# A change to a kernel

A Trainium2 kernel in raw Bass. Each change is traced through the code before it is run; then its result is given, and at the end why.

## The inputs

From the reference program:

~~~python
D_MODEL = 1024
BATCH = 1
SEQ = 256
DEPTH = 2
BRANCH_W = 512
N_BRANCH = 3
CONV_K = 3
POOL_WINDOWS = (2, 4, 8, 16)
N_POOL_GROUPS = 4
POOL_GROUP_W = BRANCH_W // N_POOL_GROUPS
N_HEADS = 8
N_KV_HEADS = 2
HEAD_DIM = 64
KV_W = N_KV_HEADS * HEAD_DIM
WINDOW = 128
BLOCK = 128
ROPE_THETA = 10000.0
NEG_INF = -1e30
D_FF = 3584
N_EXPERTS = 8
TOP_K = 2
D_FF_EXPERT = 1792
PLE_DIM = 256
EPS = 1e-6
OFF_CONV_C = BRANCH_W
OFF_CONV_U = 2 * BRANCH_W
OFF_POOL = 3 * BRANCH_W
OFF_Q = OFF_POOL + BRANCH_W
OFF_K = OFF_Q + N_HEADS * HEAD_DIM
OFF_V = OFF_K + KV_W
OFF_GATE = OFF_V + KV_W
D_IN = OFF_GATE + N_BRANCH * D_MODEL
kernel_name = 'hybrid_conv_pool_swa_moe_trunk'
_drawn_inputs = setup_inputs
def setup_inputs(seed: int = 0) -> dict:
    key = jax.random.key(seed)
    ks = jax.random.split(key, 24)
    def nrm(k, shape, scale):
        return jax.random.normal(k, shape, jnp.float32) * scale
    def gain(k, shape):
        return 1.0 + 0.01 * jax.random.normal(k, shape, jnp.float32)
    n_dense = (DEPTH + 1) // 2
    n_moe = DEPTH // 2
    return {
        'x': nrm(ks[0], (BATCH, SEQ, D_MODEL), 1.0),
        'p': nrm(ks[1], (DEPTH, BATCH, SEQ, PLE_DIM), 1.0),
        'positions': jnp.broadcast_to(jnp.arange(SEQ, dtype=jnp.int32), (BATCH, SEQ)),
        'norm_mix_g': gain(ks[2], (DEPTH, D_MODEL)),
        'w_in': nrm(ks[3], (DEPTH, D_MODEL, D_IN), D_MODEL ** -0.5),
        'conv_w': nrm(ks[4], (DEPTH, CONV_K, BRANCH_W), CONV_K ** -0.5),
        'pool_w': nrm(ks[5], (DEPTH, N_POOL_GROUPS, POOL_GROUP_W, POOL_GROUP_W), POOL_GROUP_W ** -0.5),
        'pool_scale': 1.0 + 0.1 * jax.random.normal(ks[6], (DEPTH, BRANCH_W), jnp.float32),
        'attn_sinks': nrm(ks[7], (DEPTH, N_HEADS), 1.0),
        'w_branch': nrm(ks[8], (DEPTH, N_BRANCH, BRANCH_W, D_MODEL), BRANCH_W ** -0.5),
        'w_out': nrm(ks[9], (DEPTH, D_MODEL, D_MODEL), D_MODEL ** -0.5),
        'norm_ffn_g': gain(ks[10], (DEPTH, D_MODEL)),
        'ffn_w_gu': nrm(ks[11], (n_dense, D_MODEL, 2 * D_FF), D_MODEL ** -0.5),
        'ffn_w_down': nrm(ks[12], (n_dense, D_FF, D_MODEL), D_FF ** -0.5),
        'moe_router': nrm(ks[13], (n_moe, D_MODEL, N_EXPERTS), D_MODEL ** -0.5),
        'moe_w_gu': nrm(ks[14], (n_moe, N_EXPERTS, D_MODEL, 2 * D_FF_EXPERT), D_MODEL ** -0.5),
        'moe_w_down': nrm(ks[15], (n_moe, N_EXPERTS, D_FF_EXPERT, D_MODEL), D_FF_EXPERT ** -0.5),
        'norm_ple_g': gain(ks[16], (DEPTH, D_MODEL)),
        'ple_w_proj': nrm(ks[17], (DEPTH, PLE_DIM, D_MODEL), PLE_DIM ** -0.5),
        'ple_w_gate': nrm(ks[18], (DEPTH, D_MODEL, D_MODEL), D_MODEL ** -0.5),
        'final_norm_g': gain(ks[19], (D_MODEL,)),
    }
def setup_inputs(seed=0):
    import zlib
    import numpy as np
    out = dict(_drawn_inputs(seed))
    spreads = {}
    factors = {'norm_mix_g': 2.716,
     'attn_sinks': 19.205,
     'norm_ffn_g': 13.046,
     'norm_ple_g': 200.0,
     'final_norm_g': 182.558,
     'p': 3.937,
     'ple_w_proj': 3.944,
     'ple_w_gate': 5.795}
    for name, (base, spread) in spreads.items():
        noise = np.random.default_rng([zlib.crc32(name.encode()), seed]).standard_normal(out[name].shape)
        drawn = base * np.exp(spread * noise) if base else spread * noise
        out[name] = __import__('jax').numpy.asarray(drawn.astype(out[name].dtype))
    for name, factor in factors.items():
        out[name] = (out[name] * factor).astype(out[name].dtype)
    return out
~~~

## The kernel

This version passes the check below. Parts that the changes do not touch are left out, as marked.

~~~python
from contextlib import ExitStack
import numpy as np
import concourse.bass as bass
from concourse import mybir
F32 = mybir.dt.float32
F32R = mybir.dt.float32r
I32 = mybir.dt.int32
U32 = mybir.dt.uint32
ALU = mybir.AluOpType
ACT = mybir.ActivationFunctionType
AX = mybir.AxisListType
P = 128
D = 1024
SEQ = 256
NB = SEQ // P
KD = D // P
DEPTH = 2
BW = 512
CH = BW // P
HEADS, KV_HEADS, HD = 8, 2, 64
HALF = HD // 2
D_FF = 3584
EXPERTS = 8
D_FFE = 1792
PLE = 256
EPS = 1e-6
NEG = -1e30
OFF_POOL, OFF_Q, OFF_K, OFF_GATE = 1536, 2048, 2560, 2816
RAW, SPLIT = 7, 3
TILE = 2048
BODY_F = 7
BODY_TILES = 3 * BODY_F
MIX, ATT, ATT_OUT = 2, 1, 11
PROJ_BANKS = (0, 2)
SCATTER_BANKS = (2, 0)
T_CHAN = 3
T_GATE = T_CHAN + 8
T_OUT = T_GATE + 18
FFN_BODIES = [D_FF // (256 * BODY_F), EXPERTS]
T_FFN = [T_OUT + 4, T_OUT + 5]
T_PROJ = [T_FFN[0] + BODY_TILES * FFN_BODIES[0], T_OUT + 4]
T_PLE = [T_PROJ[0] + 1, T_FFN[1] + BODY_TILES * FFN_BODIES[1]]
LAYER_T0 = [0, T_PLE[0] + 4]
N_TILES = LAYER_T0[1] + T_PLE[1] + 4
def swiglu_blocks(moe, kind, f):
    if moe:
        return (0,) if kind == "" else ()
    if f:
        return (0, 1) if kind == "" else ()
    return {"a": (), "b": (0,), "": (1,)}[kind]
# ... lines 51 to 72 left out
def turn_order(n):
    if n % 4 == 1:
        return [(b, half) for half in range(2) for b in range(NB)]
    return [(b, half) for b in range(NB) for half in range(2)]
def turn_bank(n, blk, half):
    return (6 + blk if half == 0 else 2 * blk) if n == 2 else (6, 4)[half] + blk
def trunk(nc, x, p, positions, norm_mix_g, w_in, conv_w, pool_w, pool_scale, attn_sinks, w_branch,
# ... lines 80 to 82 left out
    with ctx:
        def sb(name, shape, dt=F32):
            return ctx.enter_context(nc.sbuf_tensor(name, shape, dt))
        def sem(name):
            return ctx.enter_context(nc.semaphore(name))
        raw = sb("raw", [P, RAW, TILE])
        split = sb("split", [P, SPLIT, 2, TILE], F32R)
        X = sb("X", [P, NB, D])
        Y = sb("Y", [P, NB, D])
        M = sb("M", [P, NB, D])
# ... lines 93 to 125 left out
        ms = sb("ms", [P, NB, 2])
# ... lines 127 to 145 left out
        G = sb("G", [P, NB, P], F32R)
        GT = sb("GT", [P, SEQ], F32R)
# ... lines 148 to 165 left out
        ps = ctx.enter_context(nc.psum_tensor("ps", [P, 8, 512], F32))
# ... lines 167 to 176 left out
        ms_plus = sem("ms_plus")
        ms_ready, rstd_ready, y_ready = sem("ms_ready"), sem("rstd_ready"), sem("y_ready")
# ... lines 179 to 202 left out
        x_ffn = [sem(f"x_ffn{i}") for i in range(3)]
# ... lines 204 to 207 left out
        g_ready = [None] + [sem(f"g_ready{i}") for i in (1, 2)]
        route_done = [None] + [sem(f"route_done{i}") for i in (1, 2)]
        gT_ready = [None] + [sem(f"gT_ready{i}") for i in (1, 2)]
        ws_ready = [None] + [sem(f"ws_ready{i}") for i in (1, 2)]
        gathered = [None] + [sem(f"gathered{i}") for i in (1, 2)]
        xe_hi = [None] + [sem(f"xe_hi{i}") for i in (1, 2)]
        xe_lo = [None] + [sem(f"xe_lo{i}") for i in (1, 2)]
        ye_hi = [None] + [sem(f"ye_hi{i}") for i in (1, 2)]
        ye_lo = [None] + [sem(f"ye_lo{i}") for i in (1, 2)]
        scattered = [None] + [sem(f"scattered{i}") for i in (1, 2)]
        landed2 = [sem(f"landed2_{i}") for i in range(RAW)]
        hi_ready2, lo_ready2, tile_used2 = sem("hi_ready2"), sem("lo_ready2"), sem("tile_used2")
        stored = sem("stored")
        STREAMS = {1: (landed, hi_ready, lo_ready, tile_used),
                   2: (landed2, hi_ready2, lo_ready2, tile_used2)}
        def slot(t, s, n):
            return split[:, t % SPLIT, s, :].rearrange("p (k n) -> p k n", n=n)
        def raw_slot(t, n):
            return raw[:, t % RAW, :].rearrange("p (k n) -> p k n", n=n)
        def wait_product(eng, b, last, signal, n, t, i=0, per=0, stream=1):
            if b == last:
                eng.wait_ge(STREAMS[stream][3], t + 1 + i * per)
            else:
                eng.wait_ge(signal, n)
        def wait_half(eng, b, nh, signal, n0, t, i=0, per=0):
            if (b, nh) == (NB - 1, 1):
                eng.wait_ge(tile_used, t + 1 + i * per)
            else:
                eng.wait_ge(signal, n0 + 2 * b + nh + 1)
        def cols(nh):
            return slice(nh * 512, (nh + 1) * 512)
        def scores_of(u):
            return sc[:, :] if u % 3 == 2 else tmp[:, u % 3 * 512:(u % 3 + 1) * 512]
        def halves(a):
            return a.rearrange("p (h n) -> p h n", h=2)
        def two_banks(b0):
            return ps[:, b0:b0 + 2, :]
        block = ctx.enter_context(nc.Block())
        @block.sync
        def _(sp):
            def fetch(t, parts, i=0, per=0, stream=1):
                land, _, lo, _ = STREAMS[stream]
                if t >= RAW:
                    sp.wait_ge(lo, t - RAW + 1 + i * per)
                for dst, src in parts:
                    sp.dma_start(dst, src).then_inc(land[t % RAW], 32 // len(parts))
            def rows(w, k0, nk, c0, n):
                return w[k0 * P:(k0 + nk) * P, c0:c0 + n].rearrange("(k p) n -> p k n", p=P)
            def ffn(stream, t0, w_gu, w_down, d_ff, f0, i=0):
                j = 0
                for step, kind, f in body_schedule(False):
# ... lines 259 to 272 left out
                    j += 1
            def experts(stream, t0):
                with sp.Fori(0, EXPERTS) as e:
                    gu = moe_w_gu[0, bass.ds(e, 1)].rearrange("e k n -> (e k) n")
                    dn = moe_w_down[0, bass.ds(e, 1)].rearrange("e k n -> (e k) n")
                    ffn(stream, t0, gu, dn, D_FFE, 0, e)
            for b in range(NB):
                sp.dma_start(X[:, b, :], x[0, b * P:(b + 1) * P, :]).then_inc(x_in[b], 16)
            for l in range(DEPTH):
# ... lines 282 to 304 left out
                if l:
# ... lines 306 to 308 left out
                    with sp.If(more > 0):
# ... lines 310 to 312 left out
                        experts(2, BODY_TILES)
                        sp.wait_ge(lo_ready2, (EXPERTS + 1) * BODY_TILES)
                for i in range(4):
                    fetch(u + i, [(raw_slot(u + i, D), rows(ple_w_gate[l], 2 * i, 2, 0, D))])
# ... lines 317 to 323 left out
        def on_all(row):
            return row.broadcast_to([P, row.shape[-1]])
        @block.gpsimd
        def _(pool):
# ... lines 328 to 335 left out
            pool.iota(slot_row[:, :], pattern=[[1, P]], base=0, channel_multiplier=0,
                      allow_small_or_imprecise_dtypes=True).then_inc(consts, 1)
            pool.wait_ge(cstep, 3)
            pool.affine_select(out=ident[:, :], in_=ident[:, :], compare_op=ALU.not_equal, fill=1.0,
# ... lines 340 to 381 left out
                def chain(ins, n):
                    ins.then_inc(pool_step, 1)
                    pool.wait_ge(pool_step, n)
# ... lines 385 to 404 left out
            for l in range(DEPTH):
                for n in range(3):
                    if l and n == 2:
                        pool.wait_ge(logit_done, NB)
                        pool.memset(ye[:, :, :].bitcast(U32), 0).then_inc(ye_lo[1], 2)
                        pool.memset(GT[:, :].bitcast(U32), 0).then_inc(gT_ready[1], 1)
                    if n == 1:
# ... lines 412 to 419 left out
        def _(act):
            def split_hi(t, i=0, per=0, stream=1):
                land, hi, _, used = STREAMS[stream]
                visits = BODY_TILES // RAW if per else 0
                act.wait_ge(land[t % RAW], 32 * (t // RAW + 1) + i * (32 * visits))
                if t >= SPLIT:
                    act.wait_ge(used, t - SPLIT + 1 + i * per)
                act.activation(split[:, t % SPLIT, 0, :], raw[:, t % RAW, :], ACT.Copy).then_inc(hi, 1)
            def turn_hi(n, places=None):
                for at, (b, half) in enumerate(turn_order(n)):
                    if places is None or at in places:
                        act.wait_ge(turned, 4 * n + at + 1)
                        act.activation(hT[:, 0, 4 * half:4 * half + 4, b * P:(b + 1) * P],
                                       ps[:, turn_bank(n, b, half), :].rearrange("p (k n) -> p k n", k=4),
                                       ACT.Copy).then_inc(hT_hi, 1)
            def mean_square(b, nh, ready, count):
                act.wait_ge(ready, count)
                act.activation(Y[:, b, cols(nh)], X[:, b, cols(nh)], ACT.Square, scale=D ** -0.5,
                               accum_out=ms[:, b, nh:nh + 1]).then_inc(ms_ready, 1)
            def yn_hi_of(b):
                act.wait_ge(y_ready, 2 * (NB * 4 + b + 1))
                act.activation(yn[:, 0, b], Y[:, b, :], ACT.Copy).then_inc(yn_hi, 1)
            def proj_out_of(l, b):
                wait_half(act, b, 1, proj_done, 3 * l, LAYER_T0[l] + T_PROJ[l])
                act.activation(halves(M[:, b, :]), two_banks(PROJ_BANKS[b]), ACT.Copy
                               ).then_inc(proj_out, 1)
            def p_hi(l, bank):
                act.wait_ge(p_turned, l + 1)
                act.activation(pT[:, 0], ps[:, bank, :].rearrange("p (k n) -> p k n", k=2), ACT.Copy
                               ).then_inc(pT_hi, 1)
            def softmax_exp(l, u):
                nh, n = (4, P) if u < 2 else (2, SEQ)
                h0 = 4 * u if u < 2 else 2 * (u - 2)
                act.wait_ge(masked, 6 * l + u + 1)
                for h in range(nh):
                    s = scores_of(u)[:, h * n:(h + 1) * n]
                    act.activation(s, s, ACT.Exp, bias=nmx[:, u % 2, h:h + 1],
                                   accum_out=den[:, u % 2, h:h + 1])
                act.activation(esk[:, u % 2, 0:nh], esk[:, u % 2, 0:nh], ACT.Exp).then_inc(exped, 1)
            def body(s, nb, moe, t0, i, last_split):
                stream = 2 if s == 2 else 1
                aT = aT_moe if moe else aT_dense
                j = 0
                for step, kind, f in body_schedule(moe):
                    if step == "swiglu" or (step == "tile" and kind == "b"):
                        for b in swiglu_blocks(moe, kind, f):
                            wait_product(act, b, nb - 1, gu_done, f + 1 + i * BODY_F,
                                         t0 + (3 * f if f else 1), i, BODY_TILES, stream)
                            bank = 4 + (f % 2 if moe else b)
                            act.activation(sg[:, b, 0:256], ps[:, bank, 0:256], ACT.Silu
                                           ).then_inc(silu_ready[s], 1)
                    if step == "tile":
                        if j + 2 < BODY_TILES + last_split:
                            split_hi(t0 + j + 2, i, BODY_TILES, stream)
                        j += 1
                    elif step == "turn":
                        act.wait_ge(a_turned[s], f + 1 + i * BODY_F)
                        act.activation(aT[:, f % 2, 0], ps[:, 6 + f % 2, 0:nb * SEQ].rearrange(
                            "p (k n) -> p k n", k=2), ACT.Copy).then_inc(aT_hi[s], 1)
                    elif step == "route":
                        act.wait_ge(route_done[s], 1 + i)
                        act.activation(GT[:, :], ps[:, 2, 0:SEQ], ACT.Copy).then_inc(gT_ready[s], 1)
                    elif step == "gather":
                        gather_hi(s, 2 + i * 2)
                    elif step == "close" and moe:
                        act.wait_ge(STREAMS[stream][3], t0 + BODY_TILES + i * BODY_TILES)
                        act.wait_ge(ws_ready[s], 1 + i)
                        for nh in range(2):
                            act.activation(ye[:, 0, nh * 512:(nh + 1) * 512], ps[:, nh, :], ACT.Copy,
                                           scale=w_slot[:, 0:1]).then_inc(ye_hi[s], 1)
            def gather_hi(s, n):
                for half in range(2):
                    act.wait_ge(gathered[s], n + half + 1)
                    act.activation(xe[:, 0, 4 * half:4 * half + 4, :],
                                   ps[:, 2 + half, :].rearrange("p (k n) -> p k n", k=4), ACT.Copy
                                   ).then_inc(xe_hi[s], 1)
            def experts(s, t0):
                gather_hi(s, 0)
                if s == 2:
                    act.wait_ge(tile_used, LAYER_T0[1] + T_PLE[1])
                    act.sem_inc(hi_ready2, BODY_TILES)
                    for t in range(2):
                        split_hi(BODY_TILES + t, stream=2)
                with act.Fori(0, EXPERTS - 1) as e:
                    body(s, 1, True, t0, e, 2)
                body(s, 1, True, t0, EXPERTS - 1, 0)
            act.dma_start(pos_i[:, :], positions[0].rearrange("(b p) -> p b", p=P),
                          allow_slow_non_contiguous=True).then_inc(pos_in, 16)
            act.dma_start(freq[:, :], on_all(inv_freq)).then_inc(pos_in, 16)
            act.dma_start(g_row[:, :], on_all(gains[0])).then_inc(g_first, 16)
# ... lines 510 to 520 left out
            for l in range(DEPTH):
# ... lines 522 to 586 left out
                split_hi(t0 + T_OUT + 5)
                if l:
                    yn_hi_of(0)
                for nh in range(2):
                    mean_square(1, nh, x_out, 4 * l + nh + 3)
                turn_hi(4 * l + 2, (2, 3))
                if l == 0:
                    with act.Fori(0, FFN_BODIES[0]) as i:
                        body(0, NB, False, t0 + T_FFN[0], i, 2)
                    added, seen, halved = x_ffn[0], 1 + 4 * (FFN_BODIES[0] - 1), True
                else:
                    yn_hi_of(1)
                    proj_out_of(1, 0)
                    proj_out_of(1, 1)
                    act.wait_ge(sel_ready, 2)
                    act.activation(wts[:, :, 1:2], wts[:, :, 0:1], ACT.Exp).then_inc(route_step, 1)
                    split_hi(t0 + T_OUT + 6)
                    experts(1, t0 + T_FFN[1])
                    added, seen, halved = x_ffn[1], 1 + NB * EXPERTS, False
                u = t0 + T_PLE[l]
                if l:
                    act.wait_ge(routed, 1)
                    more = act.value_load(more_i[0:1, 0:1], min_val=0, max_val=1)
                    with act.If(more > 0):
                        experts(2, BODY_TILES)
                        act.wait_ge(tile_used2, (EXPERTS + 1) * BODY_TILES)
                        act.wait_ge(x_ffn[2], 1 + NB * (EXPERTS + 1))
                if l:
                    split_hi(u)
                for nh in range(2):
                    mean_square(0, nh, added, seen + (nh + 1 if halved else 1))
                if l == 0:
                    split_hi(u + 1)
                for nh in range(2):
                    mean_square(1, nh, added, seen + (nh + 3 if halved else 2))
                if l:
                    split_hi(u + 1)
                if l == 0:
                    proj_out_of(0, 0)
                turn_hi(4 * l + 3, (0, 1))
                if l == 0:
                    proj_out_of(0, 1)
                turn_hi(4 * l + 3, (2, 3))
                split_hi(u + 2)
                split_hi(u + 3)
# ... lines 632 to 647 left out
        def _(dve):
            done = [0]
            def chain(ins):
                done[0] += 1
                ins.then_inc(dve_step, 1)
                dve.wait_ge(dve_step, done[0])
            def split_lo(t, i=0, per=0, stream=1):
                _, hi, lo, _ = STREAMS[stream]
                dve.wait_ge(hi, t + 1 + i * per)
                dve.tensor_tensor(split[:, t % SPLIT, 1, :], raw[:, t % RAW, :],
                                  split[:, t % SPLIT, 0, :].bitcast(F32), ALU.subtract).then_inc(lo, 1)
            def norm(n, b):
                if n:
                    dve.wait_ge(g_in, 16 * n)
                else:
                    dve.wait_ge(g_first, 16)
                dve.wait_ge(rstd_ready, NB * n + b + 1)
                for nh in range(2):
                    dve.scalar_tensor_tensor(out=Y[:, b, cols(nh)], in0=X[:, b, cols(nh)],
                                             scalar=rstd[:, b:b + 1], in1=g_row[:, cols(nh)],
                                             op0=ALU.mult, op1=ALU.mult).then_inc(y_ready, 1)
            def turn_lo(n, places=None):
                for at, (b, half) in enumerate(turn_order(n)):
                    if places is None or at in places:
                        dve.wait_ge(hT_hi, 4 * n + at + 1)
                        ks = slice(4 * half, 4 * half + 4)
                        dve.tensor_tensor(hT[:, 1, ks, b * P:(b + 1) * P],
                                          ps[:, turn_bank(n, b, half), :].rearrange("p (k n) -> p k n", k=4),
                                          hT[:, 0, ks, b * P:(b + 1) * P].bitcast(F32), ALU.subtract
                                          ).then_inc(hT_lo, 1)
            def yn_lo_of(b):
                dve.wait_ge(yn_hi, b + 1)
                dve.tensor_tensor(yn[:, 1, b], Y[:, b, :], yn[:, 0, b].bitcast(F32), ALU.subtract
                                  ).then_inc(yn_lo, 1)
            def p_lo(l, bank):
                dve.wait_ge(pT_hi, l + 1)
                dve.tensor_tensor(pT[:, 1], ps[:, bank, :].rearrange("p (k n) -> p k n", k=2),
                                  pT[:, 0].bitcast(F32), ALU.subtract).then_inc(pT_lo, 1)
            def add_half_to_x(b, nh, bank, signal):
                dve.tensor_tensor(X[:, b, cols(nh)], ps[:, bank, :], X[:, b, cols(nh)], ALU.add
                                  ).then_inc(signal, 1)
            def add_to_x(b, b0, signal):
                dve.tensor_tensor(halves(X[:, b, :]), two_banks(b0), halves(X[:, b, :]), ALU.add
                                  ).then_inc(signal, 1)
# ... lines 692 to 708 left out
            def take_probs(l, u):
                dve.wait_ge(pr_turned, 6 * l + u + 1)
                dve.tensor_copy(prT[:, :, :], ps[:, 7, :].rearrange("p (c n) -> p c n", c=4)
                                ).then_inc(prT_ready, 1)
# ... lines 713 to 729 left out
            def scale_probs(l, u):
                nh = 4 if u < 2 else 2
                dve.wait_ge(exped, 6 * l + u + 1)
                chain(dve.tensor_tensor(rden[:, 0:nh], den[:, u % 2, 0:nh], esk[:, u % 2, 0:nh], ALU.add))
                chain(dve.reciprocal(rden[:, 0:nh], rden[:, 0:nh]))
                s3 = scores_of(u).rearrange("p (h n) -> p h n", h=nh)
                for h in range(nh):
                    ins = dve.tensor_scalar(s3[:, h, :], s3[:, h, :], rden[:, h:h + 1], None, ALU.mult)
                ins.then_inc(probs, 1)
            def build_g(s, col, signal):
                for b in range(NB):
                    ins = dve.tensor_scalar(G[:, b, :], slot_row[:, :], rank[:, b, bass.ds(col, 1)], None,
                                            ALU.is_equal)
                ins.then_inc(signal, 1)
            def gather_lo(s, n):
                for half in range(2):
                    dve.wait_ge(xe_hi[s], n + half + 1)
                    ks = slice(4 * half, 4 * half + 4)
                    dve.tensor_tensor(xe[:, 1, ks, :], ps[:, 2 + half, :].rearrange("p (k n) -> p k n", k=4),
                                      xe[:, 0, ks, :].bitcast(F32), ALU.subtract).then_inc(xe_lo[s], 1)
            def body(s, nb, moe, t0, i, last_split):
                stream = 2 if s == 2 else 1
                aT = aT_moe if moe else aT_dense
                j = 0
                for step, kind, f in body_schedule(moe):
                    if step == "swiglu" or (step == "tile" and kind == "b"):
                        for b in swiglu_blocks(moe, kind, f):
                            dve.wait_ge(silu_ready[s], nb * f + b + 1 + i * (nb * BODY_F))
                            bank = 4 + (f % 2 if moe else b)
                            dve.tensor_tensor(tmp[:, b * 256:(b + 1) * 256], ps[:, bank, 256:512],
                                              sg[:, b, 0:256], ALU.mult).then_inc(act_ready[s], 1)
                    if step == "tile":
                        if j + 2 < BODY_TILES + last_split:
                            split_lo(t0 + j + 2, i, BODY_TILES, stream)
                        j += 1
                    elif step == "turn":
                        dve.wait_ge(aT_hi[s], f + 1 + i * BODY_F)
                        dve.tensor_tensor(aT[:, f % 2, 1], ps[:, 6 + f % 2, 0:nb * SEQ].rearrange(
                            "p (k n) -> p k n", k=2), aT[:, f % 2, 0].bitcast(F32), ALU.subtract
                            ).then_inc(aT_lo[s], 1)
                    elif step == "scatter":
                        dve.wait_ge(scattered[s], f + 1 + i * NB)
                        add_to_x(f, SCATTER_BANKS[f], x_ffn[s])
                    elif step == "route":
                        dve.wait_ge(gT_ready[s], 2 + i)
                        dve.tensor_copy(w_slot[:, :], ps[:, 2, SEQ:SEQ + 1]).then_inc(ws_ready[s], 1)
                        build_g(s, i + 1 + (EXPERTS if s == 2 else 0), g_ready[s])
                    elif step == "gather":
                        gather_lo(s, 2 + i * 2)
                    elif step == "close" and moe:
                        for nh in range(2):
                            dve.wait_ge(ye_hi[s], nh + 1 + i * 2)
                            cols = slice(nh * 512, (nh + 1) * 512)
                            dve.scalar_tensor_tensor(out=ye[:, 1, cols], in0=ps[:, nh, :],
                                                     scalar=w_slot[:, 0:1], in1=ye[:, 0, cols].bitcast(F32),
                                                     op0=ALU.mult, op1=ALU.subtract).then_inc(ye_lo[s], 1)
                    elif step == "close":
                        for b in range(nb):
                            for nh in range(2):
                                wait_half(dve, b, nh, down_done, 3 * i, t0 + BODY_TILES - 1, i, BODY_TILES)
                                add_half_to_x(b, nh, 2 * b + nh, x_ffn[s])
            def experts(s, t0):
                dve.sem_inc(x_ffn[s], 1)
                if s == 2:
                    dve.memset(ye[:, :, :].bitcast(U32), 0).then_inc(ye_lo[s], 2)
                    dve.memset(GT[:, :].bitcast(U32), 0).then_inc(gT_ready[s], 1)
                    build_g(s, EXPERTS, g_ready[s])
                    gather_lo(s, 0)
                    dve.sem_inc(lo_ready2, BODY_TILES)
                    for t in range(2):
                        split_lo(BODY_TILES + t, stream=2)
                with dve.Fori(0, EXPERTS - 1) as e:
                    body(s, 1, True, t0, e, 2)
                body(s, 1, True, t0, EXPERTS - 1, 0)
                for b in range(NB):
                    dve.wait_ge(scattered[s], EXPERTS * NB + b + 1)
                    add_to_x(b, SCATTER_BANKS[b], x_ffn[s])
            PI = float(np.pi)
            def parts(value, bits, count):
                got = []
                for _ in range(count):
                    e = int(np.floor(np.log2(abs(value))))
                    q = 2.0 ** (e - bits + 1)
                    got.append(float(np.floor(value / q) * q))
                    value -= got[-1]
                return got
# ... lines 816 to 820 left out
            def take_off(period, bits, count):
                chain(dve.tensor_scalar(turns[:, 0], ang[:, 0], 1.0 / period, 12582912.0, ALU.mult, ALU.add))
                chain(dve.tensor_scalar(turns[:, 0], turns[:, 0], -12582912.0, None, ALU.add))
                for part in parts(period, bits, count):
                    chain(dve.scalar_tensor_tensor(out=ang[:, 0], in0=turns[:, 0], scalar=-part, in1=ang[:, 0],
                                                   op0=ALU.mult, op1=ALU.add))
# ... lines 827 to 842 left out
            for l in range(DEPTH):
# ... lines 844 to 952 left out
                if l == 0:
                    dve.sem_inc(x_ffn[0], 1)
                    with dve.Fori(0, FFN_BODIES[0]) as i:
                        body(0, NB, False, t0 + T_FFN[0], i, 2)
                    dve.wait_ge(x_ffn[0], 1 + 4 * FFN_BODIES[0])
                else:
                    dve.wait_ge(logit_done, NB)
# ... lines 960 to 1001 left out
                        chain(dve.scalar_tensor_tensor(out=comb[:, b, 0:EXPERTS], in0=hot[:, b, 1, :],
                                                       scalar=wts[:, b, 3:4], in1=comb[:, b, 0:EXPERTS],
                                                       op0=ALU.mult, op1=ALU.add))
                    chain(dve.tensor_copy(comb[:, :, EXPERTS:], comb[:, :, 0:EXPERTS]))
                    experts(1, t0 + T_FFN[1])
                    more = dve.value_load(more_i[0:1, 0:1], min_val=0, max_val=1)
                    with dve.If(more > 0):
                        experts(2, BODY_TILES)
                        dve.wait_ge(tile_used2, (EXPERTS + 1) * BODY_TILES)
                        dve.wait_ge(x_ffn[2], 1 + NB * (EXPERTS + 1))
                    dve.wait_ge(x_ffn[1], 1 + NB * (EXPERTS + 1))
                u = t0 + T_PLE[l]
                if l:
                    split_lo(u)
                norm(3 * l + 2, 0)
                if l == 0:
                    split_lo(u + 1)
                norm(3 * l + 2, 1)
                turn_lo(4 * l + 3, (0, 1))
                if l:
# ... lines 1022 to 1043 left out
        def _(pe):
            def product(dst, lh, rh, start, stop):
                pe.matmul(dst, lh[0], rh[0], start=start, stop=False)
                pe.matmul(dst, lh[0], rh[1], start=False, stop=False)
                return pe.matmul(dst, lh[1], rh[0], start=False, stop=stop)
            def pair(buf, *index):
                return [buf[(slice(None), s) + index] for s in range(2)]
            def tile_pair(t, n, k, cols):
                return [slot(t, s, n)[:, k, cols] for s in range(2)]
            def turn(n, src, ready, places=None):
                for at, (b, half) in enumerate(turn_order(n)):
                    if places is None or at in places:
                        pe.wait_ge(*ready(b, half))
                        for k in range(4):
                            ins = pe.transpose(ps[:, turn_bank(n, b, half), k * P:(k + 1) * P],
                                               src[:, b, (4 * half + k) * P:(4 * half + k + 1) * P],
                                               ident[:, :])
                        ins.then_inc(turned, 1)
            def y_of(n):
                return lambda b, half: (y_ready, 2 * (NB * n + b) + half + 1)
            def turn_p(l, bank):
                pe.wait_ge(p_in[l], 16)
                for k in range(2):
                    for b in range(NB):
                        ins = pe.transpose(ps[:, bank, k * SEQ + b * P:k * SEQ + (b + 1) * P],
                                           p_sb[:, b, k * P:(k + 1) * P], ident[:, :])
                ins.then_inc(p_turned, 1)
            def tokens(b):
                return slice(b * P, (b + 1) * P)
            def wide(t, tiles, n_tiles, lhs, banks, ready, done=None, between=None):
                for b in range(NB):
                    for condition in ready(b):
                        pe.wait_ge(*condition)
                    for i in tiles:
                        if b == 0:
                            pe.wait_ge(lo_ready, t + i + 1)
                        for nh in range(2):
                            for k in range(2):
                                ins = product(ps[:, banks[b] + nh, :], pair(lhs, 2 * i + k, tokens(b)),
                                              tile_pair(t + i, D, k, slice(nh * 512, (nh + 1) * 512)),
                                              i == 0 and k == 0, i == n_tiles - 1 and k == 1)
                                if between and b == NB - 1 and i == tiles[-1] and nh == 1 and k == 0:
                                    between()
                            if done is not None and i == tiles[-1] and (b, nh) != (NB - 1, 1):
                                ins.then_inc(done, 1)
                        if b == NB - 1:
                            ins.then_inc(tile_used, 1)
# ... lines 1091 to 1104 left out
            def att_turn(l, u):
                pe.wait_ge(probs, 6 * l + u + 1)
                if u:
                    pe.wait_ge(prT_ready, 6 * l + u)
                for i in range(4):
                    ins = pe.transpose(ps[:, 7, i * P:(i + 1) * P], scores_of(u)[:, i * P:(i + 1) * P],
                                       ident[:, :])
                ins.then_inc(pr_turned, 1)
# ... lines 1113 to 1130 left out
            def first_chunk(t0, i):
                for b in range(NB):
                    for half in range(2):
                        pe.wait_ge(hT_lo, 8 + 2 * b + half + 1)
                        if b == 0:
                            pe.wait_ge(lo_ready, t0 + half + 1 + i * BODY_TILES)
                        for k in range(4):
                            ins = product(ps[:, 4 + b, :], pair(hT, 4 * half + k, tokens(b)),
# ... lines 1139 to 1147 left out
            def turn_chunk(s, nb, f, i):
                pe.wait_ge(act_ready[s], nb * (f + 1) + i * (nb * BODY_F))
                for k in range(2):
                    for b in range(nb):
                        ins = pe.transpose(ps[:, 6 + f % 2, (k * nb + b) * P:(k * nb + b + 1) * P],
                                           tmp[:, b * 256 + k * P:b * 256 + (k + 1) * P], ident[:, :])
                ins.then_inc(a_turned[s], 1)
            def body(s, nb, moe, t0, i):
# ... lines 1156 to 1160 left out
                for step, kind, f in body_schedule(moe):
# ... lines 1162 to 1165 left out
                    elif step == "tile":
                        t = t0 + j
                        pe.wait_ge(lo, t + 1 + i * BODY_TILES)
                        if kind in "ab":
                            k0 = 0 if kind == "a" else 4
                            if moe and f == 0:
                                pe.wait_ge(xe_lo[s], (1 if kind == "a" else 2) + i * 2)
                            for b in range(nb):
                                bank = 4 + (f % 2 if moe else b)
                                if kind == "a" and moe and f >= 2:
                                    pe.wait_ge(act_ready[s], f - 1 + i * BODY_F)
                                if kind == "a" and not moe and f >= 1:
                                    pe.wait_ge(act_ready[s], nb * (f - 1) + b + 1 + i * (nb * BODY_F))
                                for k in range(4):
                                    for m, (sl, sr) in enumerate(((0, 0), (0, 1), (1, 0))):
# ... lines 1181 to 1186 left out
                        else:
                            pe.wait_ge(aT_lo[s], f + 1 + i * BODY_F)
                            if f == 0:
                                pe.wait_ge(x_ffn[s], 1 + NB + i * NB if moe else 1 + i * 4)
                            for b in range(nb):
                                for nh in range(2):
                                    for k in range(2):
                                        for m, (sl, sr) in enumerate(((0, 0), (0, 1), (1, 0))):
                                            ins = pe.matmul(ps[:, 2 * b + nh, :],
                                                            aT[:, f % 2, sl, k, tokens(b)],
                                                            slot(t, sr, D)[:, k, nh * 512:(nh + 1) * 512],
                                                            start=f == 0 and k + m == 0,
                                                            stop=f == BODY_F - 1 and k == 1 and m == 2)
                                    if f == BODY_F - 1 and not moe and (b, nh) != (nb - 1, 1):
                                        ins.then_inc(down_done, 1)
                                if f == BODY_F - 2 and b < nb - 1:
                                    turn_chunk(s, nb, f + 1, i)
                        ins.then_inc(used, 1)
                        j += 1
                    elif step == "turn":
                        if f < BODY_F - 1 or moe:
                            turn_chunk(s, nb, f, i)
                    elif step == "scatter":
                        if f == 0:
                            pe.wait_ge(ye_lo[s], 2 + i * 2)
                            pe.wait_ge(xe_lo[s], 2 + i * 2)
                            pe.wait_ge(gT_ready[s], 1 + i)
                        scatter(s, f, NB * i + f)
                    elif step == "route":
                        pe.wait_ge(x_ffn[s], 1 + NB + i * NB)
                        for b in range(NB):
                            pe.transpose(ps[:, 2, tokens(b)], G[:, b, :].bitcast(F32), ident[:, :])
                        for b in range(NB):
                            ins = pe.matmul(ps[:, 2, SEQ:SEQ + 1], G[:, b, :].bitcast(F32),
                                            comb[:, b, bass.ds(i + (EXPERTS if s == 2 else 0), 1)],
                                            start=b == 0, stop=b == NB - 1)
                        ins.then_inc(route_done[s], 1)
                    elif step == "gather":
                        pe.wait_ge(g_ready[s], 2 + i)
                        pe.wait_ge(gT_ready[s], 2 + i)
                        gather(s)
            def scatter(s, b, n):
                bank = SCATTER_BANKS[b]
                for nh in range(2):
                    for k in range(2):
                        ins = pe.matmul(ps[:, bank + nh, :], GT[:, tokens(b)], ye[:, k, nh * 512:(nh + 1) * 512],
                                        start=k == 0, stop=k == 1)
                ins.then_inc(scattered[s], 1)
            def gather(s):
                for k in range(KD):
                    for m, (b, part) in enumerate(((0, 0), (0, 1), (1, 0), (1, 1))):
                        ins = pe.matmul(ps[:, 2 + k // 4, k % 4 * P:(k % 4 + 1) * P],
                                        yn[:, part, b, k * P:(k + 1) * P], G[:, b, :],
                                        start=m == 0, stop=m == 3)
                    if k % 4 == 3:
                        ins.then_inc(gathered[s], 1)
            def logits(b):
                pe.wait_ge(hT_lo, 24 + 2 * (b + 1))
                for k in range(KD):
                    for s in range(2):
                        ins = pe.matmul(ps[:, 6, b * 2 * EXPERTS:(b + 1) * 2 * EXPERTS],
                                        hT[:, s, k, tokens(b)],
                                        router_split[:, k].rearrange("p s e -> p (s e)"),
                                        start=k + s == 0, stop=k + s == KD)
                ins.then_inc(logit_done, 1)
            def experts(s, t0):
                pe.wait_ge(g_ready[s], 1)
                if s == 1:
                    pe.wait_ge(yn_lo, NB)
                gather(s)
                with pe.Fori(0, EXPERTS) as e:
                    body(s, 1, True, t0, e)
                pe.wait_ge(ye_lo[s], 2 * (EXPERTS + 1))
                pe.wait_ge(gT_ready[s], EXPERTS + 1)
                pe.wait_ge(xe_lo[s], 2 * (EXPERTS + 1))
                for b in range(NB):
                    scatter(s, b, EXPERTS * NB + b)
            def proj_part(b, nh):
                t = LAYER_T0[1] + T_PROJ[1]
                if b + nh == 0:
                    pe.wait_ge(lo_ready, t + 1)
                if nh == 0:
                    pe.wait_ge(x_out, 4 + 2 * (b + 1))
                for k in range(2):
                    ins = product(ps[:, PROJ_BANKS[b] + nh, :], pair(pT, k, tokens(b)),
                                  tile_pair(t, D, k, slice(nh * 512, (nh + 1) * 512)), k == 0, k == 1)
                ins.then_inc(tile_used if b and nh else proj_done, 1)
            pe.wait_ge(consts, 9)
            turn(0, Y, y_of(0))
            for l in range(DEPTH):
# ... lines 1277 to 1394 left out
                else:
                    pe.wait_ge(sel_ready, 1)
                    pe.matmul(ps[:, 6, 64:80], below[:, :], sel[:, :, :].rearrange("p b e -> p (b e)"),
                              start=True, stop=False)
                    pe.matmul(ps[:, 6, 72:80], ones[:, :], sel[:, 0, :], start=False, stop=True)
                    pe.matmul(ps[:, 6, 80:88], ones[:, :], sel[:, 0, :], start=True, stop=False)
                    pe.matmul(ps[:, 6, 80:88], ones[:, :], sel[:, 1, :], start=False, stop=True
                              ).then_inc(rank_done, 1)
                    pe.wait_ge(proj_out, 2 * NB)
                    experts(1, t0 + T_FFN[1])
                    more = pe.value_load(more_i[0:1, 0:1], min_val=0, max_val=1)
                    with pe.If(more > 0):
                        pe.wait_ge(x_ffn[1], 1 + NB * (EXPERTS + 1))
                        pe.sem_inc(tile_used2, BODY_TILES)
                        experts(2, BODY_TILES)
                        pe.wait_ge(x_ffn[2], 1 + NB * (EXPERTS + 1))
                u = t0 + T_PLE[l]
                if l == 0:
                    wide(t0 + T_PROJ[0], (0,), 1, pT, PROJ_BANKS,
                         lambda b: [(x_ffn[0], 1 + 4 * (FFN_BODIES[0] - 1) + 2 * b + 2)], proj_done)
                turn(4 * l + 3, Y, y_of(3 * l + 2))
                wide(u, (0, 1), 4, hT, (0, 2),
                     lambda b: [(hT_lo, 16 * l + 12 + 2 * b + 1), (proj_out, NB * l + b + 1)])
                if l == 0:
                    turn_p(1, 6)
# ... lines 1420 to 1423 left out
_INS = ["x", "p", "positions", "norm_mix_g", "w_in", "conv_w", "pool_w", "pool_scale", "attn_sinks",
        "w_branch", "w_out", "norm_ffn_g", "ffn_w_gu", "ffn_w_down", "moe_router", "moe_w_gu",
        "moe_w_down", "norm_ple_g", "ple_w_proj", "ple_w_gate", "final_norm_g"]
def kernel(**inputs):
# ... lines 1428 to 1433 left out
    args = [nc.dram_tensor(f"{n}_dram", a.shape, mybir.dt.from_np(a.dtype), kind="ExternalInput").ap()
            for n, a in arrays.items()]
    out = nc.dram_tensor("out_dram", (1, SEQ, D), F32, kind="ExternalOutput").ap()
# ... lines 1437 to 1440 left out
~~~

## The check

Each version is built for the chip and then run in the instruction-level simulator with its race detector on. The run must end, and the outputs must be finite and agree with the reference within bounds. A version can fail by a data race, a semaphore race, a deadlock, NaN or inf, wrong values, a read of memory that it has not written, or a refusal by the build. The simulator fills memory that was never written with NaN and refuses most reads of bytes that still belong to an earlier tile.

## Change 1, to the kernel above

~~~diff
--- before.py
+++ after.py
@@ -214,6 +214,7 @@
         xe_lo = [None] + [sem(f"xe_lo{i}") for i in (1, 2)]
         ye_hi = [None] + [sem(f"ye_hi{i}") for i in (1, 2)]
         ye_lo = [None] + [sem(f"ye_lo{i}") for i in (1, 2)]
+        half_down = [None] + [sem(f"half_down{i}") for i in (1, 2)]
         scattered = [None] + [sem(f"scattered{i}") for i in (1, 2)]
         landed2 = [sem(f"landed2_{i}") for i in range(RAW)]
         hi_ready2, lo_ready2, tile_used2 = sem("hi_ready2"), sem("lo_ready2"), sem("tile_used2")
@@ -482,9 +483,12 @@
                     elif step == "gather":
                         gather_hi(s, 2 + i * 2)
                     elif step == "close" and moe:
-                        act.wait_ge(STREAMS[stream][3], t0 + BODY_TILES + i * BODY_TILES)
                         act.wait_ge(ws_ready[s], 1 + i)
                         for nh in range(2):
+                            if nh:
+                                act.wait_ge(STREAMS[stream][3], t0 + BODY_TILES + i * BODY_TILES)
+                            else:
+                                act.wait_ge(half_down[s], 1 + i)
                             act.activation(ye[:, 0, nh * 512:(nh + 1) * 512], ps[:, nh, :], ACT.Copy,
                                            scale=w_slot[:, 0:1]).then_inc(ye_hi[s], 1)
             def gather_hi(s, n):
@@ -593,7 +597,6 @@
                 if l == 0:
                     with act.Fori(0, FFN_BODIES[0]) as i:
                         body(0, NB, False, t0 + T_FFN[0], i, 2)
-                    added, seen, halved = x_ffn[0], 1 + 4 * (FFN_BODIES[0] - 1), True
                 else:
                     yn_hi_of(1)
                     proj_out_of(1, 0)
@@ -602,7 +605,6 @@
                     act.activation(wts[:, :, 1:2], wts[:, :, 0:1], ACT.Exp).then_inc(route_step, 1)
                     split_hi(t0 + T_OUT + 6)
                     experts(1, t0 + T_FFN[1])
-                    added, seen, halved = x_ffn[1], 1 + NB * EXPERTS, False
                 u = t0 + T_PLE[l]
                 if l:
                     act.wait_ge(routed, 1)
@@ -610,16 +612,19 @@
                     with act.If(more > 0):
                         experts(2, BODY_TILES)
                         act.wait_ge(tile_used2, (EXPERTS + 1) * BODY_TILES)
-                        act.wait_ge(x_ffn[2], 1 + NB * (EXPERTS + 1))
-                if l:
+                        act.wait_ge(x_ffn[2], 1 + NB * EXPERTS + 4)
+                if l == 0:
+                    for nh in range(2):
+                        mean_square(0, nh, x_ffn[0], 1 + 4 * (FFN_BODIES[0] - 1) + nh + 1)
+                    split_hi(u + 1)
+                    for nh in range(2):
+                        mean_square(1, nh, x_ffn[0], 1 + 4 * (FFN_BODIES[0] - 1) + nh + 3)
+                else:
+                    mean_square(0, 0, x_ffn[1], 1 + NB * EXPERTS + 1)
+                    mean_square(1, 0, x_ffn[1], 1 + NB * EXPERTS + 2)
+                    for b in range(NB):
+                        mean_square(b, 1, x_ffn[1], 1 + NB * EXPERTS + b + 3)
                     split_hi(u)
-                for nh in range(2):
-                    mean_square(0, nh, added, seen + (nh + 1 if halved else 1))
-                if l == 0:
-                    split_hi(u + 1)
-                for nh in range(2):
-                    mean_square(1, nh, added, seen + (nh + 3 if halved else 2))
-                if l:
                     split_hi(u + 1)
                 if l == 0:
                     proj_out_of(0, 0)
@@ -801,9 +806,10 @@
                 with dve.Fori(0, EXPERTS - 1) as e:
                     body(s, 1, True, t0, e, 2)
                 body(s, 1, True, t0, EXPERTS - 1, 0)
-                for b in range(NB):
-                    dve.wait_ge(scattered[s], EXPERTS * NB + b + 1)
-                    add_to_x(b, SCATTER_BANKS[b], x_ffn[s])
+                for nh in range(2):
+                    for b in range(NB):
+                        dve.wait_ge(scattered[s], EXPERTS * NB + 2 * nh + b + 1)
+                        add_half_to_x(b, nh, SCATTER_BANKS[b] + nh, x_ffn[s])
             PI = float(np.pi)
             def parts(value, bits, count):
                 got = []
@@ -1008,8 +1014,8 @@
                     with dve.If(more > 0):
                         experts(2, BODY_TILES)
                         dve.wait_ge(tile_used2, (EXPERTS + 1) * BODY_TILES)
-                        dve.wait_ge(x_ffn[2], 1 + NB * (EXPERTS + 1))
-                    dve.wait_ge(x_ffn[1], 1 + NB * (EXPERTS + 1))
+                        dve.wait_ge(x_ffn[2], 1 + NB * EXPERTS + 4)
+                    dve.wait_ge(x_ffn[1], 1 + NB * EXPERTS + 4)
                 u = t0 + T_PLE[l]
                 if l:
                     split_lo(u)
@@ -1199,6 +1205,8 @@
                                                             stop=f == BODY_F - 1 and k == 1 and m == 2)
                                     if f == BODY_F - 1 and not moe and (b, nh) != (nb - 1, 1):
                                         ins.then_inc(down_done, 1)
+                                    if f == BODY_F - 1 and moe and nh == 0:
+                                        ins.then_inc(half_down[s], 1)
                                 if f == BODY_F - 2 and b < nb - 1:
                                     turn_chunk(s, nb, f + 1, i)
                         ins.then_inc(used, 1)
@@ -1211,7 +1219,7 @@
                             pe.wait_ge(ye_lo[s], 2 + i * 2)
                             pe.wait_ge(xe_lo[s], 2 + i * 2)
                             pe.wait_ge(gT_ready[s], 1 + i)
-                        scatter(s, f, NB * i + f)
+                        scatter(s, f)
                     elif step == "route":
                         pe.wait_ge(x_ffn[s], 1 + NB + i * NB)
                         for b in range(NB):
@@ -1225,9 +1233,9 @@
                         pe.wait_ge(g_ready[s], 2 + i)
                         pe.wait_ge(gT_ready[s], 2 + i)
                         gather(s)
-            def scatter(s, b, n):
+            def scatter(s, b, halves=(0, 1)):
                 bank = SCATTER_BANKS[b]
-                for nh in range(2):
+                for nh in halves:
                     for k in range(2):
                         ins = pe.matmul(ps[:, bank + nh, :], GT[:, tokens(b)], ye[:, k, nh * 512:(nh + 1) * 512],
                                         start=k == 0, stop=k == 1)
@@ -1256,11 +1264,12 @@
                 gather(s)
                 with pe.Fori(0, EXPERTS) as e:
                     body(s, 1, True, t0, e)
-                pe.wait_ge(ye_lo[s], 2 * (EXPERTS + 1))
                 pe.wait_ge(gT_ready[s], EXPERTS + 1)
                 pe.wait_ge(xe_lo[s], 2 * (EXPERTS + 1))
-                for b in range(NB):
-                    scatter(s, b, EXPERTS * NB + b)
+                for nh in range(2):
+                    pe.wait_ge(ye_lo[s], 2 * EXPERTS + nh + 1)
+                    for b in range(NB):
+                        scatter(s, b, (nh,))
             def proj_part(b, nh):
                 t = LAYER_T0[1] + T_PROJ[1]
                 if b + nh == 0:
@@ -1404,10 +1413,10 @@
                     experts(1, t0 + T_FFN[1])
                     more = pe.value_load(more_i[0:1, 0:1], min_val=0, max_val=1)
                     with pe.If(more > 0):
-                        pe.wait_ge(x_ffn[1], 1 + NB * (EXPERTS + 1))
+                        pe.wait_ge(x_ffn[1], 1 + NB * EXPERTS + 4)
                         pe.sem_inc(tile_used2, BODY_TILES)
                         experts(2, BODY_TILES)
-                        pe.wait_ge(x_ffn[2], 1 + NB * (EXPERTS + 1))
+                        pe.wait_ge(x_ffn[2], 1 + NB * EXPERTS + 4)
                 u = t0 + T_PLE[l]
                 if l == 0:
                     wide(t0 + T_PROJ[0], (0,), 1, pT, PROJ_BANKS,
~~~

### Trace

**Step 1. The hunks in order.**
1. New semaphores `half_down[1]` and `half_down[2]`.
2. ACT `close` (moe): bank 0 is read after `half_down[s] >= 1 + i`, bank 1 after the stream's `tile_used`.
3. ACT layer loop: `added, seen, halved` removed; the `x_ffn[2]` wait becomes `1 + NB*EXPERTS + 4`; for `l == 1` the `mean_square` order becomes (0,0), (1,0), (0,1), (1,1), touching `ms`, `Y` and `ms_ready`; `split_hi(u)` moves behind them.
4. DVE `experts` tail: four `add_half_to_x` on banks 2, 0, 3, 1, with `scattered` and `x_ffn[s]`.
5. DVE layer waits become `1 + NB*EXPERTS + 4`.
6. PE `body`: the last `nh == 0` down matmul at `f == 6` increments `half_down[s]`.
7. PE `scatter` loses `n` and gains `halves`; the `experts` tail waits `ye_lo` per half.
8. PE layer waits on `x_ffn` become `+ 4`.

**Step 2. `half_down`.** PE runs nb = 1 for moe, so at `f == 6` the `nh = 0` group ends with one increment, and the `nh = 1` group carries `used`. These are different matmuls. Trip i = 0 gives 1, i = 3 gives 4, i = 7 gives 8, and ACT waits `1 + i`: 1, 4, 8. The increment sits on the matmul itself, which the Trainium skill's PSUM page makes the completion signal. Earlier matmuls into bank 0 complete in program order. The count closes.

**Step 3. Can ACT's read of bank 0 meet a PE write?** PE is then writing bank 1 (`2 * b + nh` with b = 0). The PSUM page makes a collision a matter of bank and quadrant, so different banks are clean. The next write of bank 0 is a scatter with `SCATTER_BANKS[1] = 0`. Inside the loop `pe.wait_ge(ye_lo[s], 2 + i * 2)` stands at f = 0, ahead of it, and covers both halves of the previous close. It closes for the trips; the tail is step 5.

**Step 4. Does ACT overwrite `ye` while an older scatter reads it?** The scatters of trip i use `ye` from trip i-1. PE also waits `x_ffn[s] >= 1 + NB + i * NB` before the down products, and those additions follow `scattered`. `half_down` therefore comes after the readers. DVE writes `ye[:, 1, cols]` only after `ye_hi`. `w_slot` is covered by `ws_ready[s] >= 1 + i`, which is kept.

**Step 5. Tail of `experts`.** `ye_lo[1]` starts at 2 from the Pool memset, and seven closes give 16. The eighth expert gives 17 after half 0 and 18 after half 1. PE waits `2*8 + nh + 1`: 17, then 18. The 17 comes from DVE after it read bank 0, and after ACT's `ye_hi`, so writing bank 0 for (nh 0, b 1) is ordered. Bank 1 waits for 18. Banks 2 and 3 are covered by `xe_lo[s] >= 18`. While PE writes bank 2 or 0, the close on ACT and DVE has only bank 1 left to read. No conflict.

**Step 6. `scattered` and `x_ffn`.** Eight trips of two give `scattered = 16`. The tail signals are 17 (bank 2), 18 (bank 0), 19 (bank 3) and 20 (bank 1). DVE waits `16 + 2*nh + b + 1`: 17, 18, 19, 20, using banks `SCATTER_BANKS[b] + nh`: 2, 0, 3, 1. They match. `x_ffn` goes 1, then 17, then 18, 19, 20, 21. The waits `1 + 16 + 4 = 21` match on all three engines for both streams. While DVE reads bank 2, PE writes 0, 3 or 1, never the bank being read.

**Step 7. `mean_square` waits for X.** (0,0) waits 18, (1,0) waits 19, (0,1) waits 20, (1,1) waits 21. Each is the addition that writes that half of X. Layer 0 keeps its numbers and order: `1 + 4*(FFN_BODIES[0]-1) + nh + 1`, then `+ nh + 3`. The X side closes.

**Step 8. Who consumes `ms_ready`, and does it assume an order?** Every `mean_square` raises the same `ms_ready` by 1. The `rms` code is partly left out, so its waits must be inferred from printed lines. `norm(n, b)` waits `rstd_ready >= NB*n + b + 1`, so rstd is published per block.

Norm 4 (layer 1) narrows it further. ACT runs `yn_hi_of(0)`, which waits `y_ready >= 2 * (NB * 4 + 0 + 1) = 18`, before it issues `mean_square(1, nh, ...)`. The eighteenth `y_ready` is the second half of `norm(4, 0)`, which needs `rstd_ready >= 9`. So block 0's rstd comes out with only block 0's two squares counted, `ms_ready = 4*4 + 2 = 18`. A wait for all four would have deadlocked the passing code. The count for block b is thus at most `4n + 2b + 2`, and since it needs both halves, that value.

**Step 9. The same count in norm 5.** Norm 5 starts at `ms_ready = 20`. After the change, 21 is `ms[:, 0, 0]` and 22 is `ms[:, 1, 0]`. A block-0 rms waiting for 22 is released there and reads `ms[:, 0, 1]`, which ACT writes in the third square, raising 23. The write first waits for `x_ffn[1] >= 20`. Before the change 22 meant both halves of block 0, so the removed order carried this guarantee.

**Step 10. Is anything else ordering that read?** DVE's `norm(5, 0)` stands behind `split_lo(u)`, which needs the moved `split_hi(u)`, hence all four squares. That delays DVE's use of rstd and its write of Y. It does not hold the rms engine: DVE has no rms between `experts` and `norm`, nor does ACT's printed stretch, so rms runs on another queue, evidently Pool. Pool's printed waits before norm 5 (`logit_done`) are long past. A Pool read and an ACT write of `ms[:, 0, 1]` are then unordered. Only a hidden special case for n = 5 would close it, and the diff touches no rms line.

**Step 11. Remaining places.** `split_hi(u)` behind the squares makes no cycle: the squares need DVE additions that precede `split_lo(u)`. `then_inc` calls stay one per instruction. `halves` as a PE parameter is a tuple and shadows the helper harmlessly. Two more semaphores are small against the 256 on the core, of which some are reserved.

**Step 12. Forecast.** The half-wise close and scatter hold on every count. The reordered squares do not: block 0's rstd is released by the square of block 1's first half and reads `ms[:, 0, 1]` while nothing orders ACT's write of it. The detector should report a data race before the stale mean square becomes a wrong value. The remaining doubt is the unprinted wait in `rms`.

Verdict before the run: it fails with a data race (chance of passing: 12 in 100).

### Result

The version failed with a data race.

~~~text
RaceCondition: Single-core race (core 0)
READ(ms) without proper synchronization with prior op WRITE(ms) which is Activation instruction #650, but this READ is only synchronized with Activation instructions through #649.
Prior Instruction I-2513 : ACT Activation wait:S[x_ffn1]>=20 out=[dt.float32@Y_set+512:[[2048, 128], [1, 512]], dt.float32@ms_set+1:[[4, 128], [1, 1]]] in=[dt.float32@X_set+512:[[2048, 128], [1, 512]], 0, 0.03125, 0] func=ActivationFunctionType.Square  update:S[ms_ready]++1
Current Instruction I-1177 :  PL TensorScalarPtr wait:S[ms_ready]>=22 out=[dt.float32@rstd_set:[[2, 128], [1, 1]]] in=[dt.float32@ms_set:[[4, 128], [1, 1]], dt.float32@ms_set+1:[[4, 128], [1, 1]], 0.000001] op0=AluOpType.add reverse0=False op1=AluOpType.add reverse1=False apply_transpose=False is_tensor_scalar_addr=False is_scalar_tensor_tensor=False is_tensor_tensor_scan=False negate_second_output=False  update:S[ms_plus]++1
~~~

## Trying a fix

Step 9 found it: Pool's I-1177 waits ms_ready>=22 and reads both columns of ms block 0, while 22 is raised by mean_square(1, 0). I-2513, Activation #650, writes ms_set+1 after x_ffn1>=20; the wait covers only #649. Count 22 must come from #650.

~~~diff
--- before.py
+++ after.py
@@ -434,8 +434,10 @@
                                        ps[:, turn_bank(n, b, half), :].rearrange("p (k n) -> p k n", k=4),
                                        ACT.Copy).then_inc(hT_hi, 1)
-            def mean_square(b, nh, ready, count):
+            def mean_square(b, nh, ready, count, signal=1):
                 act.wait_ge(ready, count)
-                act.activation(Y[:, b, cols(nh)], X[:, b, cols(nh)], ACT.Square, scale=D ** -0.5,
-                               accum_out=ms[:, b, nh:nh + 1]).then_inc(ms_ready, 1)
+                ins = act.activation(Y[:, b, cols(nh)], X[:, b, cols(nh)], ACT.Square, scale=D ** -0.5,
+                                     accum_out=ms[:, b, nh:nh + 1])
+                if signal:
+                    ins.then_inc(ms_ready, signal)
             def yn_hi_of(b):
                 act.wait_ge(y_ready, 2 * (NB * 4 + b + 1))
@@ -622,7 +624,7 @@
                 else:
                     mean_square(0, 0, x_ffn[1], 1 + NB * EXPERTS + 1)
-                    mean_square(1, 0, x_ffn[1], 1 + NB * EXPERTS + 2)
+                    mean_square(1, 0, x_ffn[1], 1 + NB * EXPERTS + 2, 0)
                     for b in range(NB):
-                        mean_square(b, 1, x_ffn[1], 1 + NB * EXPERTS + b + 3)
+                        mean_square(b, 1, x_ffn[1], 1 + NB * EXPERTS + b + 3, b + 1)
                     split_hi(u)
                     split_hi(u + 1)
~~~

The order of squares stays. Their increments become 1, 0, 1, 2, so ms_ready reads 21, 21, 22, 24: 22 follows both halves of block 0, and 24 follows all four, as before. The unsignalled square precedes #650 in ACT's queue, as the exponentials in softmax_exp precede their one signal. Block 1's unprinted wait is likely 24. The remaining risk is a fault later in the tail, which the first message hid. Chance of passing: 88 in 100.

The patched version passed the check.

The run confirms that 22, raised with block 0's second half, orders Pool's read; the patched version was not run on a chip. The patch cures the fault, adds no wait and keeps the reordered squares and the half-wise tail. It gives up one count per square: 23 is never reached alone. Block 1's wait stays unprinted: step 8's count `4n + 2b + 2` gives 24 for n = 5 and b = 1, and the pass fits that but does not show the wait. No other place to mend shows.

## Why change 1 failed

The rule comes from the code and the message: a semaphore count tells how many increments came, not which write. Before the change the squares ran (0,0), (0,1), (1,0), (1,1), so block 0's count meant that both its halves were written. A chip would be harmed too (not run): by the message nothing orders Pool's read after that write, so it can take norm 4's old value for that half.

The trace in hindsight. The forecast was right, and step 9 decided it. Step 8 derived the wait from `yn_hi_of(0)` and `rstd_ready`, since `rms` is left out; "evidently Pool" in step 10 was an inference. The message settles both. Step 3's "The next write of bank 0 is a scatter" rests on the left-out `body_schedule`; the message does not speak to it. The simulator's pass of the patched version, which keeps the half-wise close and scatter, raised no objection to them.

To carry over. When a change reorders instructions that all raise one counting semaphore, list for each waiter which writes its count now stands for, even if the total and each producer's own wait are right. Where the waiter is not printed, its count may follow from a neighbour that would otherwise deadlock.
